# A change to a kernel

A Trainium2 kernel in raw Bass. Each change is traced through the code before it is run; then its result is given, and at the end why.

## The inputs

From the reference program:

~~~python
D_MODEL = 1024
BATCH = 1
SEQ = 512
DEPTH = 2
DEC_BATCH = 8
DEC_SEQ = 1
PAST_LEN = 512
PAGE_SIZE = 128
N_EVEN = (DEPTH + 1) // 2
N_ODD = DEPTH // 2
RMS_EPS = 1e-6
NEG = -1e30
HEAD_DIM = 64
A_HEADS = 8
A_WIDTH = A_HEADS * HEAD_DIM
A_BRANCHES = ((128, 1), (512, 4), (2048, 16))
A_MAX_WINDOW = 2048
A_KEYS = 128
A_BLOCK = 128
POOL_WINDOWS = (2, 4, 8, 16)
POOL_GROUPS = 4
POOL_WIDTH = D_MODEL - A_WIDTH
POOL_GROUP_DIM = POOL_WIDTH // POOL_GROUPS
POOL_HIST = max(POOL_WINDOWS) - 1
EVEN_IN = 3 * A_WIDTH + POOL_WIDTH
EVEN_MIX = A_WIDTH + POOL_WIDTH
GDN_HEADS = 8
GDN_DK = 128
GDN_DV = 128
GDN_QK = GDN_HEADS * GDN_DK
GDN_VW = GDN_HEADS * GDN_DV
GDN_CONV_CH = 2 * GDN_QK + GDN_VW
CONV_WIDTH = 4
GDN_CHUNK = 64
ODD_IN = GDN_CONV_CH + GDN_VW + 2 * GDN_HEADS
FFN_HIDDEN = -(-8 * D_MODEL // (3 * 256)) * 256
kernel_name = 'hybrid_dilated_pool_gdn_decoder_step'
F32 = jnp.float32
~~~

The reference program's inputs, by name, type and shape:

~~~text
x_prompt: float32 [1, 512, 1024]
x_sample: float32 [8, 1, 1024]
state_a_k: float32 [1, 8, 512, 8, 64]
state_a_v: float32 [1, 8, 512, 8, 64]
state_pool: float32 [1, 8, 15, 512]
state_conv: float32 [1, 8, 3, 3072]
state_gdn: float32 [1, 8, 8, 128, 128]
norm_mix: float32 [2, 1024]
norm_ffn: float32 [2, 1024]
w_in_a: float32 [1, 1024, 2048]
w_out_a: float32 [1, 1024, 1024]
w_pool: float32 [1, 4, 128, 128]
pool_scale: float32 [1, 512]
w_in_c: float32 [1, 1024, 4112]
w_conv_c: float32 [1, 4, 3072]
a_log_c: float32 [1, 8]
dt_bias_c: float32 [1, 8]
norm_out_c: float32 [1, 128]
w_out_c: float32 [1, 1024, 1024]
w_ffn_gate: float32 [2, 1024, 2816]
w_ffn_up: float32 [2, 1024, 2816]
w_ffn_down: float32 [2, 2816, 1024]
norm_final: float32 [1024]
~~~

## The kernel

This version passes the check below. Parts that the changes do not touch are left out, as marked.

~~~python
import math
from contextlib import ExitStack
import concourse.bass as bass
import numpy as np
from concourse import mybir
F32 = mybir.dt.float32
F32R = mybir.dt.float32r
ALU = mybir.AluOpType
ACT = mybir.ActivationFunctionType
AX = mybir.AxisListType
P = 128
D_MODEL = 1024
SEQ = 512
NS = 8
T = SEQ + NS
TH = T // 2
KD = D_MODEL // P
# ... lines 18 to 20 left out
PAST = 512
POOL_HIST = 15
POOL_WINDOWS = (2, 4, 8, 16)
QB = SEQ // P
# ... lines 25 to 30 stand in the diff
SLOT = 2048
LEVELS = (1, 2, 4, 8, 16, 32, 64)
EPS = 1e-6
NEG = -1e30
KEYS_A = 128
KEYS_B = 96
KEYS = KEYS_A + KEYS_B + 1
# ... lines 38 to 44 stand in the diff
N_FFN1 = N_OUT_C + KD
N_ALL = N_FFN1 + N_FFN
BLOCK = KD * P
# ... lines 48 to 93 left out
def attention_table():
    d = np.arange(P)[:, None] + 3 * P - np.arange(SEQ)[None, :]
    count = np.vectorize(log_count)(np.arange(-P, SEQ + P + 1))
# ... lines 97 to 109 left out
NORM_ROWS = (0, 2, 1, 3, 4)
class Steps:
    def __init__(self, sem, names):
        self.sem, self.names, self.n = sem, {x: n for n, x in enumerate(names)}, 0
        assert len(self.names) == len(names)
    def at(self, name, turn=0):
        return turn * len(self.names) + self.names[name] + 1
    def all(self, turn=1):
        return turn * len(self.names)
    def done(self, name, instruction):
        assert self.names[name] == self.n % len(self.names), (name, self.n)
        self.n += 1
        instruction.then_inc(self.sem, 1)
def build(nc, a, o):
    ctx = ExitStack()
    with ctx:
        def sem(name):
            return ctx.enter_context(nc.semaphore(name))
        def sb(name, cols, dt=F32, stack=ctx):
            shape = [P, *cols] if isinstance(cols, (list, tuple)) else [P, cols]
            return stack.enter_context(nc.sbuf_tensor(name, shape, dt))
        NL = len(LEVELS)
        xT = sb("xT", [KD, T])
        const = sb("const", C_END)
        par = sb("par", 48)
        wconv = sb("wconv", [CONV, 3 * GH])
        rstd = sb("rstd", T)
        ssum = sb("ssum", T)
        sq = sb("sq", [2, T])
        w_raw = sb("w_raw", [2, BLOCK])
        w_hi = sb("w_hi", [2, BLOCK], F32R)
        w_lo = sb("w_lo", [2, BLOCK], F32R)
        with ExitStack() as s:
            gateT = sb("gateT", [KD, T], F32, s)
        with ExitStack() as s:
# ... lines 145 to 150 stand in the diff
        h_lo = sb("h_lo", [KD, T], F32R)
        with ExitStack() as s:
            x_tok = sb("x_tok", [QB, D_MODEL], F32, s)
# ... lines 154 to 156 left out
        with ExitStack() as s:
# ... lines 158 to 173 left out
            with ExitStack() as s1:
# ... lines 175 to 177 left out
                o_tok = sb("o_tok", [QB, P], F32, s1)
                dec_sel = sb("dec_sel", P, F32, s1)
                att_col = sb("att_col", [2, 4, QB], F32, s1)
            with ExitStack() as s1:
                histT = sb("histT", [4, NS, POOL_HIST], F32, s1)
                cnt = sb("cnt", [4, T], F32, s1)
                wpool = sb("wpool", [4, P], F32, s1)
                run = sb("run", [2, T], F32, s1)
                tail = sb("tail", NS, F32, s1)
                pooled = sb("pooled", [2, T], F32, s1)
        with ExitStack() as s:
            gate_n = sb("gate_n", T, F32, s)
# ... lines 190 to 195 stand in the diff
            delta = sb("delta", G_END, F32, s)
            chist = sb("chist", [3 * GH, NS, CONV - 1], F32, s)
            cprod = sb("cprod", [3 * GH, NS], F32, s)
# ... lines 199 to 204 left out
            with ExitStack() as s1:
                rows = sb("rows", T, F32, s1)
                wab_hi = sb("wab_hi", [KD, P], F32R, s1)
# ... lines 208 to 258 left out
        acc = ctx.enter_context(nc.psum_tensor("acc", [P, 4, 512], F32))
        aux = ctx.enter_context(nc.psum_tensor("aux", [P, 4, 512], F32))
# ... lines 261 to 264 left out
        def apart(engine):
            engine.nop()
        def half_cols(x, n, second=False):
            k = x.rearrange("p c (k two s) -> p (c k) two s", two=2, s=1 << n)
            return k[:, :, 1 if second else 0, :]
        def odd_even(x):
            return x.rearrange("p (g two) m -> p two g m", two=2)
        def kept(n):
            d = 2 * P + (1 << n)
            two = tw[:, 0:2 * d].rearrange("p (two d) -> p two d", two=2)[:, :, 0:2 * P]
# ... lines 275 to 280 stand in the diff
            return aux[:, 2 * pair:2 * pair + 2, 0:TH]
        def gate_rows(h):
            if h < 4:
# ... lines 284 to 287 left out
        def column(tensor, n):
            return tensor[:, n:n + 1] if isinstance(n, int) else tensor[:, bass.ds(n, 1)]
# ... lines 290 to 303 left out
        w_loaded = [sem("w_loaded0"), sem("w_loaded1")]
        w_hi_made, w_lo_made = sem("w_hi_made"), sem("w_lo_made")
        acc_full = sem("acc_full")
# ... lines 307 to 312 stand in the diff
        k_stored = [sem("k_stored0"), sem("k_stored1")]
        delta_in, crow_in, wab_in, acol_in, s_read, s_stored, st_stored, zr_stored = (
            sem(n) for n in ("delta_in", "crow_in", "wab_in", "acol_in", "s_read", "s_stored", "st_stored", "zr_stored"))
        stored = sem("stored")
        copied = sem("copied")
        y_stored = sem("y_stored")
        y_fin_made = sem("y_fin_made")
        up = {e: Steps(sem(f"up_{e}"), n) for e, n in {
# ... lines 321 to 323 left out
        }.items()}
# ... lines 325 to 401 left out
        at = {e: Steps(sem(f"mix_{e}"), n) for e, n in
              {"pe": pe_att, "dve": dve_att, "act": act_att, "pool": pool_att}.items()}
# ... lines 404 to 434 left out
        gate_silu, gate_og, gate_hi, gate_lo = (sem(f"gate_{n}") for n in ("silu", "og", "hi", "lo"))
# ... lines 436 to 441 left out
        def column_blocks(w, k0=0, kt=KD, cols=None):
# ... lines 443 to 446 left out
        def _(sp):
            def load(n, slot, src, kt=KD):
                if not isinstance(n, int) or n >= 2:
                    sp.wait_ge(w_lo_made, n - 1)
                sp.dma_start(w_raw[:, slot, 0:kt * P].rearrange("p (k m) -> p k m", m=P), src).then_inc(w_loaded[slot], 16)
# ... lines 452 to 459 left out
            def cached(dst, src, t, signal):
                keys = src[0, :, :, 2 * t:2 * t + 2].rearrange("b t h d -> t b (h d)")
                sp.dma_start(dst[:, :, 0, :], keys[PAST - KEYS_A:PAST]).then_inc(signal, 16)
                sp.dma_start(dst[0:KEYS_B, :, 1, :], keys[0:PAST - KEYS_A:4]).then_inc(signal, 16)
# ... lines 464 to 487 left out
            cached(cv[0], a["state_a_v"], 2, cv_in[0])
            own_values(1)
            load(N_OUT_A, 0, out_a[0])
            sp.wait_ge(pe_at.sem, pe_at.at("dec_out1"))
            cached(cv[1], a["state_a_v"], 3, cv_in[1])
            own_values(2)
            load(N_OUT_A + 1, 1, out_a[1])
            own_values(3)
            sp.dma_start(o["pool_sample"][0, :, 0:POOL_HIST - 1, :], a["state_pool"][0, :, 1:POOL_HIST, :]).then_inc(copied, 16)
            sp.dma_start(o["conv_sample"][0, :, 0:CONV - 2, :], a["state_conv"][0, :, 1:CONV - 1, :]).then_inc(copied, 16)
            for n in range(2, KD, 1):
# ... lines 499 to 516 stand in the diff
                    k0 += kt
            ffn(0, N_FFN0)
            in_c = column_blocks(w_in_c, cols=4 * QK)
            out_c = column_blocks(w_out_c)
            a_dve, b_dve = ga["dve"], gb["dve"]
            def turn(it, par, b_on=True, ahead=None):
                if not isinstance(it, int) or it:
                    conv_prompt = o["conv_prompt"][0, 0].rearrange("i (r h m) -> h i r m", r=3, m=P)[it - 1]
                    conv_sample = o["conv_sample"][0, :, CONV - 2].rearrange("b (r h m) -> h b r m", r=3, m=P)[it - 1]
                if b_on:
                    gdn_prompt = o["gdn_prompt"][0, 0].rearrange("h k v -> h k v")[it - 2]
                    gdn_sample = o["gdn_sample"][0].rearrange("b h k v -> h k b v")[it - 2]
                    if not isinstance(it, int) or it > 2:
                        sp.wait_ge(s_stored, 16 * (it - 2))
                    sp.dma_start(s_in[:], a["state_gdn"][0].rearrange("b h k v -> h k b v")[it - 2]).then_inc(s_read, 16)
                load(N_IN_C + 3 * it + 2, par, in_c[2 * GH + it])
                if not isinstance(it, int) or it:
                    sp.wait_ge(a_dve.sem, a_dve.at("z_v", it - 1))
                    sp.dma_start(conv_prompt, z_rows[0:3]).then_inc(zr_stored, 16)
                    sp.dma_start(conv_sample, z_rows[3:11]).then_inc(zr_stored, 16)
                load(N_IN_C + 3 * it + 3, 1 - par, ahead[0] if ahead else in_c[it + 1])
                if b_on:
                    sp.wait_ge(b_dve.sem, b_dve.at(f"s{QB - 1}", it - 2))
                    sp.dma_start(gdn_prompt, state[:]).then_inc(st_stored, 16)
                load(N_IN_C + 3 * it + 4, par, ahead[1] if ahead else in_c[GH + it + 1])
                if b_on:
                    sp.wait_ge(b_dve.sem, b_dve.at("s_new", it - 2))
                    sp.dma_start(gdn_sample, s_in[:]).then_inc(s_stored, 16)
            def tail_turn(it, first, second, third):
                gdn_prompt = o["gdn_prompt"][0, 0][it - 2]
                gdn_sample = o["gdn_sample"][0].rearrange("b h k v -> h k b v")[it - 2]
                sp.wait_ge(s_stored, 16 * (it - 2))
# ... lines 549 to 552 left out
                sp.dma_start(o["conv_prompt"][0, 0].rearrange("i (r h m) -> h i r m", r=3, m=P)[it - 1], z_rows[0:3]).then_inc(zr_stored, 16)
                sp.dma_start(o["conv_sample"][0, :, CONV - 2].rearrange("b (r h m) -> h b r m", r=3, m=P)[it - 1], z_rows[3:11]).then_inc(zr_stored, 16)
# ... lines 555 to 557 left out
                sp.dma_start(gdn_prompt, state[:]).then_inc(st_stored, 16)
# ... lines 559 to 561 left out
                sp.dma_start(gdn_sample, s_in[:]).then_inc(s_stored, 16)
# ... lines 563 to 575 left out
            sp.wait_ge(s_stored, 16 * (GH - 1))
# ... lines 577 to 592 left out
            whole, low, high = slice(0, D_MODEL), slice(0, D_MODEL // 2), slice(D_MODEL // 2, D_MODEL)
# ... lines 594 to 602 left out
            sp.wait_ge(stored, 16 * 5)
            for q in range(2):
                sp.wait_ge(k_stored[q], 32)
            sp.wait_ge(copied, 16 * (2 * NS + 2))
            sp.wait_ge(s_stored, 16 * GH)
            sp.wait_ge(st_stored, 16 * GH)
            sp.wait_ge(zr_stored, 32 * GH)
        @block.tensor
        def _(pe):
            def product(n, slot, kt, xh, xl, hi_at=None, lo_at=None):
                if not isinstance(n, int) or n >= 2:
                    pe.wait_ge(acc_read, n - 1)
                pe.wait_ge(w_hi_made, n + 1)
                thirds = ((w_hi, xh, hi_at), (w_hi, xl, lo_at), (w_lo, xh, None))
                late = kt - 1 if hi_at else kt
                runs = [(part, range(late)) for part in range(3)] + [(part, range(late, kt)) for part in range(3)]
                for part, ks in runs:
                    w, x, ready = thirds[part]
                    if part == 2:
                        pe.wait_ge(w_lo_made, n + 1)
                    for k in ks:
                        if ready:
                            pe.wait_ge(*ready(k))
                        for b in range(2):
                            last = nc.tensor.matmul(acc[:, 2 * slot + b, 0:TH], w[:, slot, k * P:(k + 1) * P],
                                                    x[:, k, b * TH:(b + 1) * TH], start=part == 0 and k == 0,
                                                    stop=part == 2 and k == kt - 1)
                last.then_inc(acc_full, 1)
            def product_by_halves(n, slot, kt, xh, xl):
                pe.wait_ge(acc_read, n - 1)
                pe.wait_ge(w_hi_made, n + 1)
                pe.wait_ge(w_lo_made, n + 1)
                for b in range(2):
                    for part, (w, x) in enumerate(((w_hi, xh), (w_hi, xl), (w_lo, xh))):
                        for k in range(kt):
                            last = nc.tensor.matmul(acc[:, 2 * slot + b, 0:TH], w[:, slot, k * P:(k + 1) * P],
                                                    x[:, k, b * TH:(b + 1) * TH], start=part == 0 and k == 0,
                                                    stop=part == 2 and k == kt - 1)
                    if b == 0:
                        fin["pe"].done("half", last)
                last.then_inc(acc_full, 1)
            def norm_sum(k):
                pe.wait_ge(ss_added, KD * k)
                for b in range(2):
                    mm = nc.tensor.matmul(aux[:, b, 0:TH], ones, ssum[:, b * TH:(b + 1) * TH], start=True, stop=True)
# ... lines 648 to 665 stand in the diff
                        product_by_halves(N_ALL - 1, 1, kt, g_hi, g_lo)
                    base += KD
                    g_base += kt
# ... lines 669 to 681 left out
                    U.done("par", nc.tensor.transpose(aux[:, 3, 64:64 + 96], par_rows[0:96, 1], ident[0:96, 0:96]))
# ... lines 683 to 692 left out
            def first_two(part, n, tiles):
# ... lines 694 to 698 left out
                for k in tiles:
                    pe.wait_ge(ready, k + 1)
                    for b in range(2):
                        last = nc.tensor.matmul(acc[:, 2 * n + b, 0:TH], w[:, n, k * P:(k + 1) * P], x[:, k, b * TH:(b + 1) * TH],
                                                start=part == 0 and k == 0, stop=part == 2 and k == KD - 1)
                if part == 2:
                    last.then_inc(acc_full, 1)
# ... lines 706 to 724 left out
            A, dve_at, act_at = at["pe"], at["dve"], at["act"]
            def turn_v(t):
                pe.wait_ge(acc_read, N_V + t + 1)
# ... lines 728 to 785 left out
            def value_sixth(j):
# ... lines 787 to 793 left out
                for k in range(4 * (j % 2), 4 * (j % 2) + 4):
                    for b in range(2):
                        last = nc.tensor.matmul(acc[:, b, 0:TH], w[:, n % 2, k * P:(k + 1) * P], x[:, k, b * TH:(b + 1) * TH],
# ... lines 797 to 805 left out
            def out_part(part, heads, m=0):
                w, x = ((w_hi, g_hi), (w_hi, g_lo), (w_lo, g_hi))[part]
                for k in heads:
                    for b in range(2):
                        last = nc.tensor.matmul(acc[:, 2 * m + b, 0:TH], w[:, m, k * P:(k + 1) * P], x[:, k, b * TH:(b + 1) * TH],
# ... lines 811 to 936 left out
            for part in range(3):
                last = out_part(part, [3])
# ... lines 939 to 941 left out
            for part in range(3):
                last = out_part(part, [3], 1)
# ... lines 944 to 949 left out
            def product_sixth(n, slot, j):
                first = isinstance(n, int) and n == N_IN_C
# ... lines 952 to 957 left out
                for k in range(4 * (j % 2), 4 * (j % 2) + 4):
                    if first and j < 4:
                        pe.wait_ge(*normed(2)["hi_at" if j < 2 else "lo_at"](k))
                    for b in range(2):
                        last = nc.tensor.matmul(acc[:, 2 * slot + b, 0:TH], w[:, slot, k * P:(k + 1) * P],
# ... lines 963 to 1002 left out
            def out_third(m, part, heads):
# ... lines 1004 to 1013 left out
                for k in heads:
                    for b in range(2):
                        last = nc.tensor.matmul(acc[:, 2 * m + b, 0:TH], w[:, m, k * P:(k + 1) * P], x[:, k, b * TH:(b + 1) * TH],
# ... lines 1017 to 1040 left out
            def turn(it, par, g_on, a_on, b_on, c_on):
# ... lines 1042 to 1074 left out
                def pairs(name, bank, at, n, op):
                    for g in range(QB // 2):
                        last = op(aux[:, bank, at + g * n:at + (g + 1) * n], g)
# ... lines 1078 to 1302 left out
            for m in range(2):
# ... lines 1304 to 1306 left out
                for part in (0, 2, 1):
                    last = out_third(m, part, [GH - 1])
# ... lines 1309 to 1325 left out
            pe.wait_ge(rstd_made, 4)
# ... lines 1327 to 1332 left out
            Z.done("sums", nc.tensor.matmul(acc[:, 2, 2 * QB:2 * QB + 2], s_tok[:, 0], ones[:, 0:2], start=True, stop=True))
# ... lines 1334 to 1337 left out
            pe.wait_ge(acc_read, N_ALL)
# ... lines 1339 to 1343 left out
        def _(act):
            def convert(n, slot, turn, kt=KD):
                act.wait_ge(w_loaded[slot], 16 * turn + 16)
                if not isinstance(n, int) or n >= 2:
                    act.wait_ge(acc_full, n - 1)
                nc.scalar.activation(w_hi[:, slot, 0:kt * P], w_raw[:, slot, 0:kt * P], ACT.Copy).then_inc(w_hi_made, 1)
            def gamma(k, m):
                return column(par, KD * NORM_ROWS[k] + m)
            def norm_tile(k, m, slot, x_sem, x_at):
# ... lines 1353 to 1359 left out
                if k < 4:
                    nc.scalar.activation(h_hi[:, m], xT[:, m], ACT.Copy, scale=gamma(k, m)).then_inc(h_hi_made, 1)
                if k and not final:
                    nc.scalar.activation(sq[:, slot], xT[:, m], ACT.Square).then_inc(sq_made, 1)
                if k == 4:
                    nc.scalar.activation(y_fin[:, m], xT[:, m], ACT.Copy, scale=gamma(k, m)).then_inc(y_fin_made, 1)
            def norm_factor(k):
                nc.scalar.preload_act_table_set("natural_log_exp_and_others")
                act.wait_ge(ss_full, k + 1)
                nc.scalar.activation(halves(rstd), auxv(0), ACT.Ln, bias=eps_col, scale=1.0 / D_MODEL).then_inc(ln_made, 1)
                act.wait_ge(ln_made, k + 1)
                nc.scalar.activation(rstd[:], rstd[:], ACT.Exp, scale=-0.5).then_inc(rstd_made, 1)
            def ffn(k, base, g_base):
# ... lines 1373 to 1394 stand in the diff
                            for s in range(2):
                                convert(base + 2 * i + s + 1, 1 - s, base // 2 + i + s)
                    else:
                        convert(base + 1, 1, base // 2, kt)
                        with act.Fori(0, KD // 2 - 1) as i:
                            for s in range(2):
                                convert(base + 2 * i + s + 2, s, base // 2 + i + 1, kt)
                                norm_tile(k + 1, 2 * i + s, s, acc_read, base + 2 * i + s + 1)
                        if base + KD < N_ALL:
                            convert(base + KD, 0, (base + KD) // 2)
                        for s in range(2):
                            norm_tile(k + 1, KD - 2 + s, s, acc_read, base + KD - 1 + s)
                    base += KD
# ... lines 1408 to 1435 left out
            nc.scalar.activation(rstd[:, SEQ:T], aux[:, 1, 0:NS], ACT.Ln, bias=eps_col, scale=1.0 / D_MODEL).then_inc(ln_made, 1)
            act.wait_ge(ln_made, 1)
            nc.scalar.activation(rstd[:], rstd[:], ACT.Exp, scale=-0.5).then_inc(rstd_made, 1)
            A, pe_at, dve_at = at["act"], at["pe"], at["dve"]
            def keep_k(x):
                act.wait_ge(pe_at.sem, pe_at.at(f"k_turned{x}"))
                if x >= 2:
                    act.wait_ge(k_stored[x % 2], 16)
# ... lines 1444 to 1507 left out
            act.wait_ge(pre_dve.sem, pre_dve.at("sp"))
# ... lines 1509 to 1536 left out
            def turn(it, par, base, g_on, a_on, b_on, c_on):
# ... lines 1538 to 1564 left out
                def silu(stage, name, h, out):
# ... lines 1566 to 1731 left out
            act.wait_ge(Z.sem, Z.at("rstd"))
# ... lines 1733 to 1737 left out
        def _(dve):
            def convert(n, slot, kt=KD):
                dve.wait_ge(w_hi_made, n + 1)
                nc.vector.tensor_tensor(w_lo[:, slot, 0:kt * P], w_raw[:, slot, 0:kt * P], w_hi[:, slot, 0:kt * P].bitcast(F32),
                                        ALU.subtract).then_inc(w_lo_made, 1)
            def norm_tile(k, m, x_sem=None, x_at=None):
# ... lines 1744 to 1746 left out
                nc.vector.scalar_tensor_tensor(h_lo[:, m], xT[:, m], column(par, KD * NORM_ROWS[k] + m), h_hi[:, m].bitcast(F32),
                                               ALU.mult, ALU.subtract).then_inc(h_lo_made, 1)
            def add_to_stream(n, m, slot):
# ... lines 1750 to 1752 left out
                dve.wait_ge(acc_full, n + 1)
                nc.vector.tensor_tensor(halves(xT[:, m]), accv(slot), halves(xT[:, m]), ALU.add).then_inc(acc_read, 1)
            def add_last(m, slot):
                Z, half = fin["dve"], (slice(0, TH), slice(TH, T))
# ... lines 1757 to 1763 left out
                dve.wait_ge(fin["pe"].sem, fin["pe"].at("half"))
                Z.done("add_a", nc.vector.tensor_tensor(xT[:, m, half[0]], acc[:, 2 * slot, 0:TH], xT[:, m, half[0]], ALU.add))
                squares(0, [(Z.sem, Z.at("add_a")), (ss_added, KD * 4 - 2)])
                dve.wait_ge(acc_full, N_ALL)
                nc.vector.tensor_tensor(xT[:, m, half[1]], acc[:, 2 * slot + 1, 0:TH], xT[:, m, half[1]], ALU.add).then_inc(acc_read, 1)
                squares(1, [(acc_read, N_ALL)])
# ... lines 1770 to 1774 left out
            def scaled(out, n, slot):
                dve.wait_ge(acc_full, n + 1)
                nc.vector.tensor_tensor(halves(out), accv(slot), halves(rstd), ALU.mult).then_inc(acc_read, 1)
# ... lines 1778 to 1801 stand in the diff
                            for s in range(2):
                                convert(base + 2 * i + s + 1, 1 - s)
                                add_to_stream(base + 2 * i + s, 2 * i + s, s)
                    else:
                        convert(base + 1, 1, kt)
                        with dve.Fori(0, KD // 2 - 1) as i:
                            for s in range(2):
                                add_to_stream(base + 2 * i + s, 2 * i + s, s)
                                convert(base + 2 * i + s + 2, s, kt)
                                norm_tile(k + 1, 2 * i + s)
                        for s in range(2):
                            add_to_stream(base + KD - 2 + s, KD - 2 + s, s)
                            if s == 0 and base + KD < N_ALL:
                                convert(base + KD, 0)
                            norm_tile(k + 1, KD - 2 + s)
                    base += KD
            U, upe = up["dve"], up["pe"]
            dve.wait_ge(upe.sem, upe.at("par"))
            U.done("par", nc.vector.tensor_copy(par[:, 0:45], aux[:, 3, 0:45]))
# ... lines 1821 to 1831 left out
            dve.wait_ge(rstd_made, 1)
            A, pe_at, act_at, pool_at = at["dve"], at["pe"], at["act"], at["pool"]
# ... lines 1834 to 2038 left out
            R.done("sp", nc.vector.scalar_tensor_tensor(abt[0:104, 2], abt[0:104, 0], 0.0, abt[0:104, 1], ALU.max, ALU.add))
# ... lines 2040 to 2077 left out
            def turn(it, par, g_on, a_on, b_on, c_on):
# ... lines 2079 to 2104 left out
                def level(n):
# ... lines 2106 to 2110 left out
                    new = aux[:, 0, P:2 * P].rearrange("p (k s) -> p k s", s=1 << n)
# ... lines 2112 to 2164 left out
                if a_on:
                    wait(ga["pe"], "u0", ha)
                    new = blocks(aux[:, 0, 2 * P:])
# ... lines 2168 to 2361 left out
            dve.wait_ge(za.sem, za.at("rstd"))
# ... lines 2363 to 2368 left out
        def _(pool):
            def add_squares(k):
# ... lines 2371 to 2373 left out
                def add(i, slots=2):
                    for s in range(slots):
# ... lines 2376 to 2379 left out
                        nc.gpsimd.tensor_tensor(ssum[:], ssum[:], sq[:, s], ALU.add).then_inc(ss_added, 1)
# ... lines 2381 to 2384 left out
            A, up_dve, pe_at, dve_at, act_at = at["pool"], up["dve"], at["pe"], at["dve"], at["act"]
# ... lines 2386 to 2397 left out
            for g in range(4):
                pool.wait_ge(acc_read, g + 1)
                src = zT[:, 12 + g]
                for n in range(g + 1):
# ... lines 2402 to 2405 left out
                    src = dst
# ... lines 2407 to 2411 left out
                A.done(f"pool{g}", nc.gpsimd.tensor_tensor(pooled[:, g % 2, 0:SEQ], mean[:, 0:SEQ], zT[:, 12 + g, 0:SEQ], ALU.subtract))
                pool.wait_ge(A.sem, A.at(f"pool{g}"))
            pool.wait_ge(dve_at.sem, dve_at.at("u_kept"))
            pool.dma_start(o["pool_prompt"][0, 0], u_tok[0:POOL_HIST]).then_inc(stored, 16)
            pool.dma_start(o["pool_sample"][0, :, POOL_HIST - 1, :], u_tok[POOL_HIST:POOL_HIST + NS]).then_inc(stored, 16)
            for t in range(4):
                pool.wait_ge(act_at.sem, act_at.at(f"k_kept{t}"))
                pool.dma_start(o["a_k_prompt"][0, 0].rearrange("(b p) h d -> p b (h d)", p=P)[:, :, t * P:(t + 1) * P],
                               k_stage[:, t % 2]).then_inc(k_stored[t % 2], 16)
            pool.wait_ge(dve_at.sem, dve_at.at("z_k3"))
            pool.dma_start(o["a_k_sample"][0].rearrange("b t h d -> b t (h d)")[:, PAST], z_tok[0:NS, 0]).then_inc(stored, 16)
            pool.wait_ge(dve_at.sem, dve_at.at("z_v3"))
# ... lines 2424 to 2434 stand in the diff
            R.done("wab_zero", nc.gpsimd.memset(wab_pad[:], 0.0))
            R.done("acol_zero", nc.gpsimd.memset(acol[:], 0.0))
            pool.wait_ge(R.sem, R.at("acol_zero"))
# ... lines 2438 to 2450 left out
            pool.wait_ge(acc_read, N_IN_C)
            pool.wait_ge(g_lo_made, FT)
# ... lines 2453 to 2488 left out
            with pool.Fori(2, GH) as it:
                turn(it, True, True)
            turn(GH, True, True)
# ... lines 2492 to 2497 stand in the diff
    "a_k_prompt": (1, 1, 512, 8, 64), "a_v_prompt": (1, 1, 512, 8, 64),
    "pool_prompt": (1, 1, 15, 512), "conv_prompt": (1, 1, 3, 3072), "gdn_prompt": (1, 1, 8, 128, 128),
    "a_k_sample": (1, 8, 513, 8, 64), "a_v_sample": (1, 8, 513, 8, 64),
    "pool_sample": (1, 8, 15, 512), "conv_sample": (1, 8, 3, 3072), "gdn_sample": (1, 8, 8, 128, 128),
}
def kernel(**inputs):
# ... lines 2504 to 2507 left out
    arrays = {name: _np.ascontiguousarray(x) for name, x in inputs.items()}
# ... lines 2509 to 2520 left out
~~~

## The check

Each version is built for the chip and then run in the instruction-level simulator with its race detector on. The run must end, and the outputs must be finite and agree with the reference within bounds. A version can fail by a data race, a semaphore race, a deadlock, NaN or inf, wrong values, a read of memory that it has not written, or a refusal by the build. The simulator fills memory that was never written with NaN and refuses most reads of bytes that still belong to an earlier tile.

## Change 1, to the kernel above

~~~diff
--- before.py
+++ after.py
@@ -25,6 +25,10 @@
 FFN = 2816
 FT = FFN // P
 PARTS = (8, 8, 6)
+PLAIN = 4
+PAIRS = FT - PLAIN
+HALF = KD // 2
+FACTORS = 7
 GH = 8
 CONV = 4
 QK = GH * P
@@ -38,7 +42,7 @@
 N_IN_A = 0
 N_OUT_A = N_IN_A + 16
 N_FFN0 = N_OUT_A + KD
-N_FFN = 2 * FT + KD * len(PARTS)
+N_FFN = 2 * PLAIN + KD * len(PARTS)
 N_IN_C = N_FFN0 + N_FFN
 N_GATE = N_IN_C + 3 * GH
 N_OUT_C = N_GATE + GH
@@ -145,6 +149,11 @@
             ck0 = sb("ck0", 4 * T, F32, s)
             sb("ck_gap", 4 * T, F32, s)
             ck1 = sb("ck1", 4 * T, F32, s)
+        with ExitStack() as s:
+            hn = []
+            for x in range(2):
+                sb(f"hn_gap{x}", HALF * T, F32, s)
+                hn.append(sb(f"hn{x}", [HALF, T], F32, s))
         g_hi = sb("g_hi", [KD, T], F32R)
         g_lo = sb("g_lo", [KD, T], F32R)
         h_hi = sb("h_hi", [KD, T], F32R)
@@ -190,6 +199,13 @@
             gate_s = sb("gate_s", T, F32, s)
             up_n = sb("up_n", T, F32, s)
             gu = sb("gu", T, F32, s)
+            b_hi = sb("b_hi", [FACTORS, HALF, TH], F32R, s)
+            with ExitStack() as s1:
+                t_raw = sb("t_raw", [FACTORS, HALF, TH], F32, s1)
+            b_lo = sb("b_lo", [FACTORS, HALF, TH], F32R, s)
+            p_raw = sb("p_raw", [2, 2, BLOCK], F32, s)
+            p_sum = sb("p_sum", [4, HALF * P], F32, s)
+            snap = sb("snap", [3, TH], F32, s)
         with ExitStack() as s:
             zc = sb("zc", [3, CONV - 1 + T], F32, s)
             y = sb("y", [3, T], F32, s)
@@ -275,6 +291,14 @@
             return two.rearrange("p two (k x s) -> p two k x s", x=2, s=1 << n)[:, :, :, 0].rearrange("p two k s -> p k two s")
         def blocks(x):
             return x.rearrange("p (c m) -> p c m", m=P)
+        f_hi, f_lo = (x[:].rearrange("p k t -> p (k t)")[:, 0:FACTORS * HALF * P].rearrange("p (f c) -> p f c", f=FACTORS) for x in (h_hi, h_lo))
+        def whole_h(k_half, t_half):
+            return hn[k_half][:, :, t_half * TH:(t_half + 1) * TH]
+        def factor_source(r, f):
+            if f in (1, 2, 4, 5):
+                return p_sum[:, (1, 2, 4, 5).index(f)]
+            side, half = {0: (0, 0), 3: (0, 1), 6: (1, 1)}[f]
+            return p_raw[:, r, side, half * HALF * P:(half + 1) * HALF * P]
         def accv(slot):
             return acc[:, 2 * slot:2 * slot + 2, 0:TH]
         def auxv(pair):
@@ -307,6 +331,14 @@
         acc_read = sem("acc_read")
         h_hi_made, h_lo_made, sq_made, ss_added = (sem(n) for n in ("h_hi_made", "h_lo_made", "sq_made", "ss_added"))
         ss_clear, ss_full, ln_made, rstd_made = (sem(n) for n in ("ss_clear", "ss_full", "ln_made", "rstd_made"))
+        hn_made, tt_made, bh_made, bl_made = (sem(n) for n in ("hn_made", "tt_made", "bh_made", "bl_made"))
+        pair_in = [sem("pair_in0"), sem("pair_in1")]
+        sum_made, fhi_made, flo_made, pair_full = (sem(n) for n in ("sum_made", "fhi_made", "flo_made", "pair_full"))
+        B_ORDER = (0, 3, 5, 1, 2, 4, 6)
+        pairs = {e: Steps(sem(f"pairs_{e}"), n) for e, n in {
+            "act": ["p1", "q", "u3", "silu"],
+            "dve": ["u4", "c11", "c22", "c12", "gu0", "gu1"],
+        }.items()}
         silu_made, gu_made, g_hi_made, g_lo_made = (sem(n) for n in ("silu_made", "gu_made", "g_hi_made", "g_lo_made"))
         ck_in = [sem("ck_in0"), sem("ck_in1")]
         cv_in = [sem("cv_in0"), sem("cv_in1")]
@@ -499,18 +531,49 @@
                 load(N_OUT_A + n, n % 2, out_a[n])
             def ffn(layer, base):
                 gate, upw = column_blocks(a["w_ffn_gate"][layer]), column_blocks(a["w_ffn_up"][layer])
-                k0 = 0
+                def pair_load(j, r):
+                    n = layer * PAIRS + j
+                    if not isinstance(n, int) or n >= 2:
+                        sp.wait_ge(flo_made, FACTORS * (n - 1))
+                    for side, w in enumerate((gate, upw)):
+                        sp.dma_start(p_raw[:, r, side].rearrange("p (k m) -> p k m", m=P), w[j + PLAIN]).then_inc(pair_in[r], 16)
+                def copy(old, new, i):
+                    if layer == 0:
+                        sp.dma_start(o[new][0].rearrange("b t h d -> b t (h d)")[:, 0:PAST][i],
+                                     a[old][0].rearrange("b t h d -> b t (h d)")[i]).then_inc(copied, 16)
+                for i in range(PLAIN):
+                    load(base + 2 * i, 0, gate[i])
+                    load(base + 2 * i + 1, 1, upw[i])
+                    if i == 1:
+                        if layer == 0:
+                            for q in range(2):
+                                sp.wait_ge(k_stored[q], 32)
+                            sp.wait_ge(stored, 16 * 5)
+                        else:
+                            sp.wait_ge(s_stored, 16 * GH)
+                            sp.wait_ge(st_stored, 16 * GH)
+                            sp.wait_ge(zr_stored, 32 * GH)
+                        sp.wait_ge(rstd_made, 2 * layer + 2)
+                        pair_load(0, 0)
+                        pair_load(1, 1)
+                    copy("state_a_k", "a_k_sample", i)
+                base += 2 * PLAIN
+                k0, j, end = 0, 2, -PLAIN
                 for part, kt in enumerate(PARTS):
-                    with sp.Fori(0, kt) as i:
-                        load(base + 2 * i, 0, gate[i + k0])
-                        load(base + 2 * i + 1, 1, upw[i + k0])
-                        if layer == 0 and part < 2:
-                            old, new = (("state_a_k", "a_k_sample"), ("state_a_v", "a_v_sample"))[part]
-                            sp.dma_start(o[new][0].rearrange("b t h d -> b t (h d)")[:, 0:PAST][i],
-                                         a[old][0].rearrange("b t h d -> b t (h d)")[i]).then_inc(copied, 16)
-                    base += 2 * kt
+                    end += kt
                     down = column_blocks(a["w_ffn_down"][layer], k0, kt)
-                    with sp.Fori(0, KD // 2) as i:
+                    for s in range(2):
+                        load(base + s, s, down[s], kt)
+                    count = min(end + 2, PAIRS) - j
+                    with sp.Fori(0, count // 2) as i:
+                        for s in range(2):
+                            pair_load(j + 2 * i + s, s)
+                            if part == 0:
+                                copy("state_a_k", "a_k_sample", PLAIN + 2 * i + s)
+                            if part == 1:
+                                copy("state_a_v", "a_v_sample", 2 * i + s)
+                    j += count
+                    with sp.Fori(1, KD // 2) as i:
                         for s in range(2):
                             load(base + 2 * i + s, s, down[2 * i + s], kt)
                     base += KD
@@ -648,18 +711,61 @@
                 mm.then_inc(ss_full, 1)
             def normed(k):
                 return {"hi_at": lambda kt: (h_hi_made, KD * k + kt + 1), "lo_at": lambda kt: (h_lo_made, KD * k + kt + 1)}
+            def pair(j, r, base, layer):
+                def factor(f, bank, first):
+                    if isinstance(j, int) and j % PAIRS == 0:
+                        pe.wait_ge(bh_made, FACTORS * layer + B_ORDER.index(f) + 1)
+                        pe.wait_ge(bl_made, FACTORS * layer + B_ORDER.index(f) + 1)
+                    pe.wait_ge(fhi_made, FACTORS * j + f + 1)
+                    for part, (w, x) in enumerate(((f_hi, b_hi), (f_hi, b_lo), (f_lo, b_hi))):
+                        if part == 2:
+                            pe.wait_ge(flo_made, FACTORS * j + f + 1)
+                        for k in range(HALF):
+                            last = nc.tensor.matmul(bank[:, 0:TH], w[:, f, k * P:(k + 1) * P], x[:, f, k], start=first and part == 0 and k == 0,
+                                                    stop=part == 2 and k == HALF - 1, skip_group_check=True)
+                    last.then_inc(pair_full, 1)
+                z, b, c, d = acc[:, 2 * r], acc[:, 2 * r + 1], aux[:, 2 * r], aux[:, 2 * r + 1]
+                dve_at, act_at = pairs["dve"], pairs["act"]
+                pe.wait_ge(acc_read, base - 1 + r)
+                if isinstance(j, int) and j % PAIRS < 2:
+                    pe.wait_ge(rstd_made, 2 * layer + 2)
+                if not isinstance(j, int) or j >= 2:
+                    pe.wait_ge(dve_at.sem, dve_at.at("gu0", j - 2))
+                factor(0, z, True)
+                factor(1, c, True)
+                pe.wait_ge(act_at.sem, act_at.at("p1", j))
+                factor(2, z, False)
+                factor(3, b, True)
+                pe.wait_ge(act_at.sem, act_at.at("q", j))
+                factor(4, z, False)
+                factor(5, d, True)
+                pe.wait_ge(act_at.sem, act_at.at("u3", j))
+                factor(6, z, False)
             def ffn(k, base, g_base):
                 product(base, 0, KD, h_hi, h_lo, **normed(k))
                 norm_sum(k)
                 product(base + 1, 1, KD, h_hi, h_lo)
+                with pe.Fori(1, PLAIN) as i:
+                    product(base + 2 * i, 0, KD, h_hi, h_lo)
+                    product(base + 2 * i + 1, 1, KD, h_hi, h_lo)
+                base += 2 * PLAIN
+                layer = g_base // FT
+                j = layer * PAIRS
                 for part, kt in enumerate(PARTS):
-                    with pe.Fori(0 if part else 1, kt) as i:
-                        product(base + 2 * i, 0, KD, h_hi, h_lo)
-                        product(base + 2 * i + 1, 1, KD, h_hi, h_lo)
-                    base += 2 * kt
+                    if part == 0:
+                        for x in range(kt - PLAIN):
+                            pair(j + x, x % 2, base, layer)
+                        j += kt - PLAIN
+                    else:
+                        with pe.Fori(0, kt // 2) as i:
+                            for s in range(2):
+                                pair(j + 2 * i + s, s, base, layer)
+                        j += kt
                     final = base + KD == N_ALL
+                    pe.wait_ge(pairs["dve"].sem, pairs["dve"].at("gu0", j - 2))
                     with pe.Fori(0, KD // 2 - 1 if final else KD // 2) as i:
                         product(base + 2 * i, 0, kt, g_hi, g_lo, lambda j: (g_hi_made, g_base + j + 1), lambda j: (g_lo_made, g_base + j + 1))
+                        pe.wait_ge(pairs["dve"].sem, pairs["dve"].at("gu0", j - 1))
                         product(base + 2 * i + 1, 1, kt, g_hi, g_lo)
                     if final:
                         product(N_ALL - 2, 0, kt, g_hi, g_lo)
@@ -1373,22 +1479,80 @@
                 convert(base + 1, 1, base // 2)
                 norm_factor(k)
                 nc.scalar.preload_act_table_set("silu_and_others")
+                layer = g_base // FT
+                pair_dve = pairs["dve"]
+                def factor_high(j, r, turn, f):
+                    if f in (1, 2, 4, 5):
+                        act.wait_ge(sum_made, 4 * j + (1, 2, 4, 5).index(f) + 1)
+                    else:
+                        act.wait_ge(pair_in[r], 32 * turn + 32)
+                    nc.scalar.activation(f_hi[:, f], factor_source(r, f), ACT.Copy).then_inc(fhi_made, 1)
+                def keep(name, j, x, r, count, read):
+                    act.wait_ge(pair_full, FACTORS * j + count)
+                    if not isinstance(j, int) or j:
+                        act.wait_ge(pair_dve.sem, pair_dve.at(read, j - 1))
+                    pairs["act"].done(name, nc.scalar.activation(snap[:, x], acc[:, 2 * r, 0:TH], ACT.Copy))
+                def pair(j, r, turn, i, g, more=True):
+                    def after(f):
+                        if more:
+                            act.wait_ge(pair_full, FACTORS * j + f + 1)
+                            factor_high(j + 1, 1 - r, turn + r, f)
+                    keep("p1", j, 0, r, 1, "c11")
+                    after(0)
+                    after(1)
+                    keep("q", j, 1, r, 3, "c12")
+                    after(2)
+                    after(3)
+                    keep("u3", j, 2, r, 5, "c22")
+                    after(4)
+                    after(5)
+                    act.wait_ge(pair_dve.sem, pair_dve.at("c12", j))
+                    pairs["act"].done("silu", nc.scalar.activation(gate_s[:], gate_n[:], ACT.Silu))
+                    after(6)
+                    act.wait_ge(pair_dve.sem, pair_dve.at("gu1", j))
+                    apart(act)
+                    nc.scalar.activation(g_hi[:, i], gu[:], ACT.Copy).then_inc(g_hi_made, 1)
+                def operand_high(f, src):
+                    nc.scalar.activation(b_hi[:, f], src, ACT.Copy).then_inc(bh_made, 1)
+                for i in range(PLAIN):
+                    n, done = base + 2 * i, PLAIN * layer + i + 1
+                    if i:
+                        convert(n + 1, 1, base // 2 + i)
+                    act.wait_ge(acc_read, n + 1)
+                    nc.scalar.activation(gate_s[:], gate_n[:], ACT.Silu).then_inc(silu_made, 1)
+                    convert(n + 2, 0, base // 2 + i + 1)
+                    if i == PLAIN - 1:
+                        act.wait_ge(acc_full, base + 2 * PLAIN)
+                        for f in range(FACTORS):
+                            factor_high(layer * PAIRS, 0, layer * PAIRS // 2, f)
+                    act.wait_ge(gu_made, done)
+                    apart(act)
+                    nc.scalar.activation(g_hi[:, i], gu[:], ACT.Copy).then_inc(g_hi_made, 1)
+                    if i == 1:
+                        act.wait_ge(hn_made, KD * (layer + 1))
+                        for f, k_half, t_half in ((0, 0, 0), (3, 1, 0), (5, 1, 1)):
+                            operand_high(f, whole_h(k_half, t_half))
+                    if i == 2:
+                        for x, f in enumerate((1, 2, 4, 6)):
+                            act.wait_ge(tt_made, 4 * layer + x + 1)
+                            operand_high(f, t_raw[:, f])
+                base += 2 * PLAIN
+                j = layer * PAIRS
                 for part, kt in enumerate(PARTS):
-                    def gate_up(i, converted=False):
-                        n = base + 2 * i
-                        if not converted:
-                            convert(n + 1, 1, base // 2 + i)
-                        act.wait_ge(acc_read, n + 1)
-                        nc.scalar.activation(gate_s[:], gate_n[:], ACT.Silu).then_inc(silu_made, 1)
-                        convert(n + 2, 0, base // 2 + i + 1)
-                        act.wait_ge(gu_made, g_base + i + 1)
-                        apart(act)
-                        nc.scalar.activation(g_hi[:, i], gu[:], ACT.Copy).then_inc(g_hi_made, 1)
                     if part == 0:
-                        gate_up(0, True)
-                    with act.Fori(0 if part else 1, kt) as i:
-                        gate_up(i)
-                    base += 2 * kt
+                        for i in range(PLAIN, kt):
+                            x = j + i - PLAIN
+                            pair(x, x % 2, x // 2, i, g_base + i)
+                        j += kt - PLAIN
+                    else:
+                        last = part == len(PARTS) - 1
+                        with act.Fori(0, kt // 2 - 1 if last else kt // 2) as i:
+                            for s in range(2):
+                                pair(j + 2 * i + s, s, j // 2 + i, 2 * i + s, g_base + 2 * i + s)
+                        if last:
+                            for s in range(2):
+                                pair(j + kt - 2 + s, s, (j + kt - 2) // 2, kt - 2 + s, g_base + kt - 2 + s, s == 0)
+                        j += kt
                     g_base += kt
                     if part < 2:
                         with act.Fori(0, KD // 2) as i:
@@ -1778,24 +1942,83 @@
             def ffn(k, base, g_base):
                 convert(base + 1, 1)
                 dve.wait_ge(rstd_made, k + 1)
+                layer = g_base // FT
+                V, pair_act = pairs["dve"], pairs["act"]
+                def factor_low(j, r, f):
+                    dve.wait_ge(fhi_made, FACTORS * j + f + 1)
+                    nc.vector.tensor_tensor(f_lo[:, f], factor_source(r, f), f_hi[:, f].bitcast(F32), ALU.subtract).then_inc(flo_made, 1)
+                def pair(j, r, i, g, more=True):
+                    z, b, c, d = acc[:, 2 * r, 0:TH], acc[:, 2 * r + 1, 0:TH], aux[:, 2 * r, 0:TH], aux[:, 2 * r + 1, 0:TH]
+                    first, second = slice(0, TH), slice(TH, T)
+                    def low(f):
+                        if more:
+                            factor_low(j + 1, 1 - r, f)
+                    low(0)
+                    low(1)
+                    dve.wait_ge(pair_act.sem, pair_act.at("q", j))
+                    V.done("u4", nc.vector.tensor_tensor(snap[:, 1], c, snap[:, 1], ALU.add))
+                    low(2)
+                    dve.wait_ge(pair_full, FACTORS * j + 4)
+                    V.done("c11", nc.vector.tensor_tensor(gate_n[:, first], b, snap[:, 0], ALU.add))
+                    low(3)
+                    dve.wait_ge(pair_act.sem, pair_act.at("u3", j))
+                    V.done("c22", nc.vector.tensor_tensor(up_n[:, second], c, snap[:, 2], ALU.add))
+                    low(4)
+                    dve.wait_ge(pair_full, FACTORS * j + 6)
+                    V.done("c12", nc.vector.tensor_tensor(gate_n[:, second], d, snap[:, 1], ALU.add))
+                    low(5)
+                    dve.wait_ge(pair_act.sem, pair_act.at("silu", j))
+                    dve.wait_ge(pair_full, FACTORS * j + 7)
+                    V.done("gu0", nc.vector.tensor_tensor(gu[:, first], z, gate_s[:, first], ALU.mult))
+                    V.done("gu1", nc.vector.tensor_tensor(gu[:, second], up_n[:, second], gate_s[:, second], ALU.mult))
+                    low(6)
+                    dve.wait_ge(g_hi_made, g + 1)
+                    nc.vector.tensor_tensor(g_lo[:, i], gu[:], g_hi[:, i].bitcast(F32), ALU.subtract).then_inc(g_lo_made, 1)
+                def operand_low(f, src):
+                    dve.wait_ge(bh_made, FACTORS * layer + B_ORDER.index(f) + 1)
+                    nc.vector.tensor_tensor(b_lo[:, f], src, b_hi[:, f].bitcast(F32), ALU.subtract).then_inc(bl_made, 1)
+                for i in range(PLAIN):
+                    n, done = base + 2 * i, PLAIN * layer + i + 1
+                    if i:
+                        convert(n + 1, 1)
+                    scaled(gate_n, n, 0)
+                    convert(n + 2, 0)
+                    scaled(up_n, n + 1, 1)
+                    dve.wait_ge(silu_made, done)
+                    dve.wait_ge(acc_read, n + 2)
+                    nc.vector.tensor_tensor(gu[:], up_n[:], gate_s[:], ALU.mult).then_inc(gu_made, 1)
+                    if i == PLAIN - 1:
+                        for f in range(FACTORS):
+                            factor_low(layer * PAIRS, 0, f)
+                    dve.wait_ge(g_hi_made, g_base + i + 1)
+                    nc.vector.tensor_tensor(g_lo[:, i], gu[:], g_hi[:, i].bitcast(F32), ALU.subtract).then_inc(g_lo_made, 1)
+                    if i == 0:
+                        for m in range(KD):
+                            nc.vector.scalar_tensor_tensor(hn[m // HALF][:, m % HALF], xT[:, m], column(par, KD * NORM_ROWS[k] + m), rstd[:], ALU.mult, ALU.mult).then_inc(hn_made, 1)
+                    if i == 1:
+                        for f, k_half, t_half in ((0, 0, 0), (3, 1, 0), (5, 1, 1)):
+                            operand_low(f, whole_h(k_half, t_half))
+                    if i == 2:
+                        for f, count in ((1, 2), (2, 4), (4, 3), (6, 4)):
+                            dve.wait_ge(tt_made, 4 * layer + count)
+                            operand_low(f, t_raw[:, f])
+                base += 2 * PLAIN
+                j = layer * PAIRS
                 for part, kt in enumerate(PARTS):
-                    def gate_up(i, converted=False):
-                        n, g = base + 2 * i, g_base + i
-                        if not converted:
-                            convert(n + 1, 1)
-                        scaled(gate_n, n, 0)
-                        convert(n + 2, 0)
-                        scaled(up_n, n + 1, 1)
-                        dve.wait_ge(silu_made, g + 1)
-                        dve.wait_ge(acc_read, n + 2)
-                        nc.vector.tensor_tensor(gu[:], up_n[:], gate_s[:], ALU.mult).then_inc(gu_made, 1)
-                        dve.wait_ge(g_hi_made, g + 1)
-                        nc.vector.tensor_tensor(g_lo[:, i], gu[:], g_hi[:, i].bitcast(F32), ALU.subtract).then_inc(g_lo_made, 1)
                     if part == 0:
-                        gate_up(0, True)
-                    with dve.Fori(0 if part else 1, kt) as i:
-                        gate_up(i)
-                    base += 2 * kt
+                        for i in range(PLAIN, kt):
+                            x = j + i - PLAIN
+                            pair(x, x % 2, i, g_base + i)
+                        j += kt - PLAIN
+                    else:
+                        last = part == len(PARTS) - 1
+                        with dve.Fori(0, kt // 2 - 1 if last else kt // 2) as i:
+                            for s in range(2):
+                                pair(j + 2 * i + s, s, 2 * i + s, g_base + 2 * i + s)
+                        if last:
+                            for s in range(2):
+                                pair(j + kt - 2 + s, s, kt - 2 + s, g_base + kt - 2 + s, s == 0)
+                        j += kt
                     g_base += kt
                     if part < 2:
                         with dve.Fori(0, KD // 2) as i:
@@ -2424,11 +2647,39 @@
             pool.dma_start(o["a_v_prompt"][0, 0].rearrange("(b p) h d -> p b (h d)", p=P), v_tok[:]).then_inc(stored, 16)
             pool.dma_start(o["a_v_sample"][0].rearrange("b t h d -> b t (h d)")[:, PAST], z_tok[0:NS, 1]).then_inc(stored, 16)
             add_squares(1)
+            def ffn(layer):
+                pool.wait_ge(hn_made, KD * (layer + 1))
+                t1, t2, t3, t4 = (t_raw[:, f] for f in (1, 2, 4, 6))
+                for x, (out, left, right) in enumerate(((t1, whole_h(0, 1), whole_h(0, 0)), (t2, whole_h(1, 1), t1),
+                                                        (t3, whole_h(1, 1), whole_h(0, 1)), (t4, whole_h(1, 0), t2))):
+                    if x in (1, 3):
+                        pool.wait_ge(tt_made, 4 * layer + x)
+                    nc.gpsimd.tensor_tensor(out, left, right, ALU.subtract).then_inc(tt_made, 1)
+                def sums(j, r, turn):
+                    a11, a12, a21, a22 = (p_raw[:, r, side, half * HALF * P:(half + 1) * HALF * P] for side in range(2) for half in range(2))
+                    s1, s2, s3, s4 = (p_sum[:, x] for x in range(4))
+                    pool.wait_ge(pair_in[r], 32 * turn + 32)
+                    for x, (out, left, right, op, f) in enumerate(((s1, a21, a22, ALU.add, 1), (s2, s1, a11, ALU.subtract, 2),
+                                                                   (s3, a11, a21, ALU.subtract, 4), (s4, a12, s2, ALU.subtract, 5))):
+                        if not isinstance(j, int) or j:
+                            pool.wait_ge(flo_made, FACTORS * (j - 1) + f + 1)
+                        if x in (1, 3):
+                            pool.wait_ge(sum_made, 4 * j + x)
+                        nc.gpsimd.tensor_tensor(out, left, right, op).then_inc(sum_made, 1)
+                j0 = layer * PAIRS
+                for x in range(2):
+                    sums(j0 + x, x, j0 // 2)
+                with pool.Fori(1, PAIRS // 2) as i:
+                    for s in range(2):
+                        sums(j0 + 2 * i + s, s, j0 // 2 + i)
             R = pre["pool"]
             pool.wait_ge(acc_full, N_OUT_A + 1)
             for q in range(2):
                 pool.wait_ge(k_stored[q], 32)
             pool.wait_ge(stored, 16 * 5)
+            ffn(0)
+            pool.wait_ge(pairs["dve"].sem, pairs["dve"].at("gu1", PAIRS - 1))
+            pool.wait_ge(g_lo_made, FT)
             pool.dma_start(delta[:], a["delta_table"]).then_inc(delta_in, 16)
             pool.dma_start(crow[0:3 * NS], a["state_conv"][0].rearrange("b i c -> (b i) c")).then_inc(crow_in, 16)
             pool.dma_start(wab_raw[:], w_in_c[:, 4 * QK:].rearrange("(k p) m -> p k m", p=P)).then_inc(wab_in, 16)
@@ -2492,6 +2743,7 @@
             pool.wait_ge(gate_lo, GH)
             turn(GH + 1, False, True)
             add_squares(3)
+            ffn(1)
             add_squares(4)
 _OUTS = {
     "y_prompt": (1, 512, 1024), "y_sample": (8, 1, 1024),
~~~

### Trace

1. Hunks in order.
   - Constants: PLAIN=4, PAIRS=18, HALF=4, FACTORS=7. N_FFN becomes 8+24=32.
   - `hn` tensors with gaps are laid over g_hi and g_lo.
   - New buffers: b_hi, t_raw/b_lo, p_raw, p_sum, snap.
   - f_hi and f_lo are views of h_hi and h_lo.
   - New semaphores: hn, tt, bh, bl, pair_in[2], sum, fhi, flo, pair_full, and two Steps.
   - SP: `pair_load`, `copy`, reordered down loads. PE: `pair`. ACT: `factor_high`, `keep`, `pair`. DVE: `factor_low`, `pair`, `hn`. Pool: `t` differences, `sums`, and new waits before the delta load.

2. Algebra. The stationary blocks are A11=gate/k0, A12=gate/k1, A21=up/k0, A22=up/k1.
   - Pool makes s1=A21+A22, s2=s1-A11, s3=A11-A21, s4=A12-s2.
   - It also makes t1=B12-B11, t2=B22-t1, t3=B22-B12, t4=B21-t2.
   - Bank z holds P1 after f0, P1+s2·t2 after f2, plus s3·t3 after f4, and plus A22·t4 after f6, which is C21.
   - `c11`=b+snap0 is A12·B21+P1. `c12`=s4·B22+(s1·t1+U2). `c22`=s1·t1+U3. The sign of t4 matches the final addition.
   - `gu0` multiplies z (up, first half) by gate first, and `gu1` uses C22. The values are right.

3. Accumulation bits. Factor 0 starts z, and factors 2, 4 and 6 use start=False. b, c and d are separate banks, so no other start clears z. 260 fp32 columns fit one bank.

4. PSUM conflicts. ACT reads z for `p1` after pair_full 7j+1, and PE waits for `p1` before factor 2. Likewise `q` precedes factor 4 and `u3` precedes factor 6. Reuse at j+2 waits for `gu0` of j, which follows u4, c11, c22 and c12 in the dve Steps count. The down products wait for gu0 at j-2 for slot 0 and at j-1 for slot 1. Bank aux 0, read by Ln, is guarded by rstd_made 2·layer+2.

5. Factor buffers. f_hi needs 3584 columns, and h_hi has 4160. `factor_high` for pair 0 waits acc_full base+8, when all plain products are done. Later trips wait pair_full 7j+f+1. f_lo follows fhi of j+1, so PE's read of the old copy is over.

6. Pair loads and turns. Part 0 has end=4 and count=4 (j 2..5), part 1 has count 8 (6..13), part 2 has count 4 (14..17), total 18. Load n waits flo_made 7(n-1): n=5 needs 28, produced inside pair 2. Pair 3 prepares pair 4, whose load needs only 21. Part 1's first pair load needs 35, which pair 3 produces. No cycle appears. Two DMAs per load give 32 per turn. Layer 1 begins at n=18, turn 9 on ACT (36//2... corrected: layer·PAIRS//2=9) and turn 9 on Pool (j0//2). They agree.

7. Down loads. ACT's last plain trip converts base+8 in slot 0. At the end of part 1 the next down block is converted with kt=8 while only six tiles were loaded. The last 256 columns are old written weights, and PE reads only kt=6 tiles, so this is harmless. Copies: a_k 4+4, a_v 8, matching `copied` 16*(2*NS+2).

8. Overlays. hn_gap0 is g_hi tiles 0..3 and hn0 is tiles 4..7; g_lo is the same for hn1. Plain trips write only tiles 0..3. Tile 4 is written after `gu1` of the first pair, by which time ACT, DVE and Pool have consumed hn. t_raw lies on b_lo: low(1) waits tt 2 (t2 has read t1), low(2) waits 4 (t4 has read t2), low(4) waits 3, low(6) waits 4. Each is in place on the same elements. B_ORDER matches ACT's issue order 0,3,5,1,2,4,6.

9. p_raw and p_sum. All seven flo increments of a pair follow both the Pool sums and ACT's reads, so SP's wait protects p_raw. `sums` waits flo_made of j-1 per factor, and sum_made for s1→s2 and s2→s4.

10. Does DVE read its own results too early? `gu1` reads up_n after the `silu` wait, which ACT raised after c12, past c22. `g_lo` reads gu after g_hi_made, which follows gu1. `c12` reads snap[:,1] written by `u4`: the waits between (pair_full 7j+4, `u3`, pair_full 7j+6, fhi) derive from none of u4's completion. Up to five Vector instructions (low 2, c11, low 3, c22, low 4) stand between; three even with `more` off (c11, c22 and none of the lows makes two). Corrected: at least two instructions stand between. The Trainium skill's VectorE page says one intervening Vector operation removes the stale read. A detector that demands a semaphore could still object.

11. Reuse of the region after layer 0. Pool waits `gu1` of pair 17 and g_lo_made 22 before loading delta, so the b operands, p_raw and gu are finished.

12. Reuse before layer 1. SP waits s_stored, st_stored and zr_stored before pair_load and before load(base+4). ACT's first b_hi write follows convert(base+4), so it inherits that. Pool's t_raw writes follow only hn_made, from DVE's trip 0, which does not inherit it. t_raw starts 37440 bytes into the region. Whether s_in, state or z_rows lie there depends on left-out allocations, so this stays open.

13. Space in bytes. The new scope is 8320+2·29120+16384+8192+3120=94256. The permanent buffers are 16640+192+384+2080+2080+4160+24576+66560=116672. The sum is 210928 against about 212,800, leaving about 1,900 for `const`, about 470 columns. C_END is left out. The printed uses (ident, ones, eps) take about 257, so it may fit, narrowly.

14. Legality. Pool touches only SBUF. Each DVE instruction takes at most one PSUM input (b, c, d or z with an SBUF partner). The F32R operands are written by ACT or DVE as F32R.

15. Weighing. Counts, algebra, slots and overlays agree. The open places are the space for `const`, Pool's t_raw write beside the last stores, and u4→c12, the riskiest new access, separated by intervening Vector instructions rather than a semaphore. None is a proven failure, so the forecast is a pass with moderate doubt, a data race being the next choice.

Verdict before the run: it passes the check (chance of passing: 60 in 100).

### Result

The version failed with a data race.

~~~text
RaceCondition: Single-core race (core 0)
READ(snap) without proper synchronization with prior op WRITE(snap) which is DVE instruction #332, but this READ is only synchronized with DVE instructions through #327.
Prior Instruction I-13206 : DVE TensorTensor wait:S[pairs_act]>=2 out=[dt.float32@snap_set+260:[[780, 128], [1, 260]]] in=[dt.float32@aux_set:[[2048, 128], [1, 260]], dt.float32@snap_set+260:[[780, 128], [1, 260]]] op=AluOpType.add  update:S[pairs_dve]++1
Current Instruction I-13218 : DVE TensorTensor wait:S[pair_full]>=6 out=[dt.float32@gate_n_set+260:[[520, 128], [1, 260]]] in=[dt.float32@aux_set+512:[[2048, 128], [1, 260]], dt.float32@snap_set+260:[[780, 128], [1, 260]]] op=AluOpType.add  update:S[pairs_dve]++1
~~~

## Trying a fix

Step 10 of the trace found this pair: DVE #332, writing `snap` at offset 260, is `u4`, and `c12` is the read ordered only through #327. Its `pair_full` >= 6 is factor 5 of pair 0. A repair needs a wait for `u4` itself, directly before `c12`.

~~~diff
--- before.py
+++ after.py
@@ -1966,4 +1966,5 @@
                     low(4)
                     dve.wait_ge(pair_full, FACTORS * j + 6)
+                    dve.wait_ge(V.sem, V.at("u4", j))
                     V.done("c12", nc.vector.tensor_tensor(gate_n[:, second], d, snap[:, 1], ALU.add))
                     low(5)
~~~

The wait asks for count 6j+1 of `pairs_dve`, which `u4` of the same pair raises earlier in DVE's own order, so the read is ordered and no cycle arises. No buffer or count changes. The other self-reads, `gu1` of `up_n` and `g_lo` of `gu`, come back through ACT's waits. What remains is a fault hidden behind this one, above all Pool's `t_raw` writes in layer 1 beside the last stores. Chance of passing: 75 in 100.

The patched version passed the check.

The pass confirms that the wait on `u4` orders the reported read; the patched version was not run on a chip. It cures the fault with one wait and gives up only `c12` starting before `u4` has finished. The forecast's "The other self-reads" leaves out `operand_low`, which reads the `hn` that DVE wrote; ACT's `hn_made` wait and `bh_made` cover it. The sentence that a repair needs the wait "directly before `c12`" is too strict: a wait that counts `u4` anywhere between `u4` and `c12`, direct or through another engine, also orders the read. Pool's `t_raw` writes drew no report.

## Why change 1 failed

The message gives the rule: for the detector, queue order alone does not synchronize a Vector instruction's read after an earlier Vector instruction's write. Before the change, the DVE product into `gu` had its order from `dve.wait_ge(acc_read, n + 2)`, which counted the write of `up_n`.

On a chip, the skill's VectorE page measured stale reads between consecutive instructions, removed by one intervening one. Here five intervene, or two in the last pair. By that page only the checker objects, though it measured two other operand patterns and this pair was not run on a chip.

The trace in hindsight. Step 10 found the exact pair and that no wait covered it, then left it with "A detector that demands a semaphore could still object." Step 15 called it "separated by intervening Vector instructions rather than a semaphore" and forecast a pass. It let a measured chip result about one intervening instruction outweigh the objection that it had named itself. The check is the simulator's detector, which that result does not bind. The printed code itself buys such orders with waits, as in `act.wait_ge(ln_made, k + 1)` before the second activation on `rstd`; the new `c12` had no counterpart. Step 10's finding that `gu1` is covered through `silu` holds: the patched version passed without a further wait there.

Step 12's open question, Pool's `t_raw` writes in layer 1 beside the last stores, lies in lines that the patched version keeps unchanged. Its run reported nothing there, and the left-out allocations prevent settling it on the page. Step 13's doubt about space did not come true, since the failing and the patched version were both built and run.

To carry over. When a rewrite makes one Vector instruction read what an earlier one on the same queue wrote, find a semaphore wait, direct or through another engine, that counts that writer, or an explicit drain between the two. For this race detector intervening instructions do not replace it, even where the skill's VectorE page measured them as enough.
